# A change to a kernel

A Trainium2 kernel in Tile. Each change is traced through the code before it is run; then its result is given, and at the end why.

## The inputs

From the reference program:

~~~python
D_MODEL = 1024
BATCH = 1
SEQ = 1024
DEPTH = 2
CTX_LEN = 256
GRID_W = 64
N_MIXERS = 3
MIXER_POOL = 0
MIXER_ATTN = 1
MIXER_RET = 2
POOL_WINDOWS = (2, 4, 8, 16)
POOL_GROUP = D_MODEL // 4
ATTN_HEADS = 8
ATTN_KV_HEADS = 2
ATTN_HEAD_DIM = D_MODEL // ATTN_HEADS
ATTN_GROUP = ATTN_HEADS // ATTN_KV_HEADS
Q_BLOCK = 128
ROPE_THETA = 10000.0
RET_HEADS = 4
RET_DK = D_MODEL // RET_HEADS
RET_DV = 2 * D_MODEL // RET_HEADS
RET_CHUNK = 128
D_FF = 2816
CONV_WIDTH = 3
EPS = 1e-6
kernel_name = 'hybrid_pool_gqa_retention_convffn_dit'
_drawn_inputs = setup_inputs
def setup_inputs(seed: int = 0) -> dict:
    key = jax.random.key(seed)
    ks = jax.random.split(key, 22)
    n_pool, n_attn, n_ret = _layer_counts()
    d = D_MODEL
    def nrm(k, shape):
        return jax.random.normal(k, shape, jnp.float32)
    def w(k, shape, fan_in, gain=1.0):
        return nrm(k, shape) * (gain * fan_in ** -0.5)
    def ones_noise(k, shape):
        return 1.0 + 0.05 * nrm(k, shape)
    decay_base = jnp.asarray(np.log(2.0 ** (5 + np.arange(RET_HEADS)) - 1.0).astype(np.float32))
    return {
        'x': nrm(ks[0], (BATCH, SEQ, d)),
        'c': nrm(ks[1], (BATCH, d)),
        'ctx': nrm(ks[2], (BATCH, CTX_LEN, d)),
        'c_ctx': nrm(ks[3], (d,)),
        'ada_w': w(ks[4], (DEPTH, d, 6 * d), d, 0.5),
        'ada_b': 0.01 * nrm(ks[5], (DEPTH, 6 * d)),
        'norm_w': ones_noise(ks[6], (DEPTH, 2, d)),
        'pool_w': w(ks[7], (n_pool, 4, POOL_GROUP, POOL_GROUP), POOL_GROUP),
        'pool_b': 0.01 * nrm(ks[8], (n_pool, d)),
        'pool_scale': ones_noise(ks[9], (n_pool, d)),
        'attn_w_qkv': w(ks[10], (n_attn, d, (ATTN_HEADS + 2 * ATTN_KV_HEADS) * ATTN_HEAD_DIM), d),
        'attn_q_gain': ones_noise(ks[11], (n_attn, ATTN_HEAD_DIM)),
        'attn_k_gain': ones_noise(ks[12], (n_attn, ATTN_HEAD_DIM)),
        'attn_w_o': w(ks[13], (n_attn, ATTN_HEADS * ATTN_HEAD_DIM, d), ATTN_HEADS * ATTN_HEAD_DIM),
        'ret_w_in': w(ks[14], (n_ret, d, 2 * RET_HEADS * RET_DK + 2 * RET_HEADS * RET_DV), d),
        'ret_decay_logit': decay_base[None, None, :] + 0.1 * nrm(ks[15], (n_ret, 2, RET_HEADS)),
        'ret_gn_w': ones_noise(ks[16], (n_ret, RET_HEADS * RET_DV)),
        'ret_w_out': w(ks[17], (n_ret, RET_HEADS * RET_DV, d), RET_HEADS * RET_DV),
        'ffn_w_up': w(ks[18], (DEPTH, d, 2 * D_FF), d),
        'ffn_conv_w': w(ks[19], (DEPTH, CONV_WIDTH, 2 * D_FF), CONV_WIDTH),
        'ffn_conv_b': 0.01 * nrm(ks[20], (DEPTH, 2 * D_FF)),
        'ffn_w_down': w(ks[21], (DEPTH, D_FF, d), D_FF),
    }
def setup_inputs(seed=0):
    import zlib
    import numpy as np
    out = dict(_drawn_inputs(seed))
    spreads = {}
    factors = {'ctx': 8.0,
     'c_ctx': 3.441,
     'ada_b': 3.839,
     'pool_b': 8.0,
     'pool_scale': 3.914,
     'attn_q_gain': 8.0,
     'attn_k_gain': 8.0,
     'ffn_conv_b': 8.0}
    for name, (base, spread) in spreads.items():
        noise = np.random.default_rng([zlib.crc32(name.encode()), seed]).standard_normal(out[name].shape)
        drawn = base * np.exp(spread * noise) if base else spread * noise
        out[name] = __import__('jax').numpy.asarray(drawn.astype(out[name].dtype))
    for name, factor in factors.items():
        out[name] = (out[name] * factor).astype(out[name].dtype)
    return out
~~~

## The kernel

This version passes the check below. Parts that the changes do not touch are left out, as marked.

~~~python
from contextlib import ExitStack
import numpy as np
import concourse.bass as bass
import concourse.tile as tile
from concourse import mybir
from concourse.masks import make_identity
from concourse._compat import with_exitstack
F32 = mybir.dt.float32
F32R = mybir.dt.float32r
AF = mybir.ActivationFunctionType
ALU = mybir.AluOpType
AX = mybir.AxisListType
PSUM = bass.MemoryType.PSUM
DRAM = bass.MemoryType.DRAM
P = 128
D = 1024
KT = D // P
LAT = 1024
# ... lines 19 to 21 left out
NLT = LAT // P
# ... lines 23 to 49 left out
def _band_table():
# ... lines 51 to 53 left out
    for g, w in enumerate(WINDOWS):
# ... lines 55 to 66 left out
def backbone(ctx: ExitStack, tc: tile.TileContext, io, out: bass.AP):
# ... lines 68 to 71 left out
    dram = ctx.enter_context(tc.tile_pool(name="dram", bufs=1, space=DRAM))
    x2_d = dram.tile([LAT, D], F32, name="x2_d")
# ... lines 74 to 93 left out
    def at(kb, *shape, r=False):
        n, o = int(np.prod(shape)), int(round(kb * 1024))
        key = o, n, r
        if key not in placed:
            placed[key] = nc.alloc_sbuf_tensor_at(
                f"a{o}_{n}{'r' if r else ''}", [P, n], F32R if r else F32, offset=arena0 + o).ap()
        v = placed[key]
        if len(shape) == 2:
            v = v.rearrange("p (a b) -> p a b", b=shape[1])
        elif len(shape) == 3:
            v = v.rearrange("p (a b c) -> p a b c", b=shape[1], c=shape[2])
        return v
# ... lines 106 to 113 left out
    tm_lat, tm_ctx = at(TM, NLT, D), at(TM + 4 * NLT, NT - NLT, D)
    def tm(i, *cut):
        v = tm_lat[:, i] if i < NLT else tm_ctx[:, i - NLT]
        return v[:, cut[0] : cut[1]] if cut else v
    def tm_pair(i):
        return tm_lat[:, i : i + 2] if i < NLT else tm_ctx
# ... lines 120 to 125 left out
    def split(hi, lo, src, lo_eng=None):
        nc.scalar.copy(hi, src)
        (lo_eng or nc.gpsimd).tensor_tensor(out=lo, in0=src, in1=hi.bitcast(F32), op=ALU.subtract)
# ... lines 129 to 144 left out
    def on(t, *fns):
        for fn in fns:
            todo.append((t, len(todo), fn))
# ... lines 148 to 164 left out
    for i in range(NT):
        src = x_in[i * P : (i + 1) * P] if i < NLT else ctx_in[(i - NLT) * P : (i - NLT + 1) * P]
        nc.sync.dma_start(tm(i), src)
# ... lines 168 to 189 left out
    def queue(key, kb, fn):
        loads.append((tenant.get(kb), fn))
        tenant[kb] = key
    def pump(key=None):
        used.add(key)
        while loads and loads[0][0] in used:
            loads.pop(0)[1]()
    def queue_ada(n, kb):
        def fn():
            u, k = units0[n // KT], n % KT
            loaded[n] = at(kb, D)
            nc.sync.dma_start(loaded[n], ada_w[0, k * P : (k + 1) * P, u * D : (u + 1) * D])
        queue(n, kb, fn)
# ... lines 203 to 231 left out
    def ada_mm(n):
        wt, k, ps = loaded.pop(n), n % KT, bank(7)[:, 0:256]
# ... lines 234 to 242 left out
    def ada_row(row=None):
        row = arow0() if row is None else row
        nc.vector.tensor_copy(row, bank(7)[:, 0:256])
        arows.append(row)
    arows = []
    def ada_turn(u, pt):
        ptv = turned_rows(arows.pop(), pt)
# ... lines 250 to 259 left out
    def square(i, out_, on_act):
        if on_act:
            nc.scalar.activation(out_, tm(i), AF.Square, accum_out=ss[:, i : i + 1])
        else:
            nc.vector.scalar_tensor_tensor(
                out=out_, in0=tm(i), scalar=1.0, in1=tm(i), op0=ALU.mult, op1=ALU.mult, accum_out=ss[:, i : i + 1])
    def rstd_of(a, b):
        rstd_from(ss[:, a:b], D, mm_[:, a:b], rs[:, a:b], tt_[:, a:b])
    def make_bands():
        nc.gpsimd.memset(ys.items[0][0:1], 0.0)
        nc.scalar.copy(zero, ys.items[0][0:1, 0:512])
        o = 0
        for v in (1, 2):
            eng = nc.vector if v == 1 else nc.gpsimd
            eng.tensor_copy(bands[v], bands[0])
            for g, w in enumerate(WINDOWS):
# ... lines 276 to 280 left out
    def scale_band(i):
        v = 1 if i in (0, NLT) else 2 if i in (NLT - 1, NT - 1) else 0
        nc.vector.tensor_scalar(out=scaled[i], in0=bands[v], scalar1=rs[:, i : i + 1], scalar2=1.0,
                                op0=ALU.mult, op1=ALU.mult)
    def window(kt, o, n):
# ... lines 286 to 291 left out
        for i in tiles:
            first = i * P - w // 2 + 1
            a, b = max(first, o), min(i * P + P + w // 2, o + n)
            if a < b:
                parts.append((i, a, b, BOFF[g] - first))
        ps = one()
        nc.tensor.matmul(ps[:, 0:n], zero[:, 0:P], zero[:, 0:n], start=True, stop=False)
        for q, (i, a, b, sh) in enumerate(parts):
            nc.tensor.matmul(ps[:, a - o : b - o], tm(i, kt * P, (kt + 1) * P), scaled[i][:, a + sh : b + sh],
                             start=False, stop=q == len(parts) - 1)
        hi, lo = (d[:, o : o + n] for d in dts[kt])
        split(hi, lo, ps[:, 0:n], nc.vector)
    def fold_scale(s, kt):
        g, b = divmod(kt, 2)
        hi, lo, a = pwl[s][0][:, g, b], pwl[s][1][:, g, b], mod[:, 0, 1, s, kt : kt + 1]
        nc.scalar.activation(hi, pwr[:, g, b], AF.Copy, scale=a)
        nc.vector.scalar_tensor_tensor(out=lo, in0=pwr[:, g, b], scalar=a, in1=hi.bitcast(F32),
                                       op0=ALU.mult, op1=ALU.subtract)
# ... lines 310 to 313 left out
    def spread(dst, col):
# ... lines 315 to 318 left out
        for c, b in ((0, 4), (512, 5)):
            nc.tensor.matmul(bank(b), ones_t, y[:, c : c + 512], start=True, stop=True)
            nc.scalar.copy(dst[:, c : c + 512], bank(b))
    def mix(i):
        s = int(i >= NLT)
        ps = pairs()
        for g in range(4):
            for b in range(2):
                hi, lo = (d[:, i * P : (i + 1) * P] for d in dts[2 * g + b])
                mm3(ps[:, g * 256 : (g + 1) * 256], hi, lo, pwl[s][0][:, g, b], pwl[s][1][:, g, b], b == 0, b == 1)
        mixps[i] = ps
    mixps = {}
    def mix_out(i, eng):
        y = ys()
        nc.vector.tensor_tensor(out=y, in0=mixps.pop(i), in1=mixrow[int(i >= NLT)], op=ALU.mult)
        eng.tensor_tensor(out=tm(i), in0=tm(i), in1=y, op=ALU.add)
    zs = at(152, KT, 32)
    def shift_a():
        nc.gpsimd.memset(zs, 0.0)
        for s in range(2):
            sh = mod[:, 0, 0, s]
            for g, w in enumerate(WINDOWS):
# ... lines 341 to 343 left out
            nc.vector.tensor_tensor(out=zs[:, :, s], in0=zs[:, :, s], in1=sh, op=ALU.subtract)
# ... lines 345 to 356 left out
    def add_bias(i, eng):
        eng.tensor_tensor(out=tm(i), in0=tm(i), in1=brow[int(i >= NLT)], op=ALU.add)
    def square2(i):
        square(i, xh2[i], True)
    def norm2(i):
        nc.vector.tensor_scalar(out=xh2[i], in0=tm(i), scalar1=rs[:, i : i + 1], scalar2=None, op0=ALU.mult)
# ... lines 363 to 390 left out
    for q, u in enumerate(units0[:5]):
# ... lines 392 to 408 left out
    for n, i in enumerate(range(NT)):
# ... lines 410 to 414 left out
        on(t, lambda i=i: add_bias(i, nc.gpsimd if i >= NLT else nc.vector))
# ... lines 416 to 424 left out
    T3 = 0.648
# ... lines 426 to 428 left out
    class Ffn:
# ... lines 430 to 445 left out
        def split_up(self, j, half):
            split(*self.wups[half], self.raw.pop((j, half)).rearrange("p (k f) -> p k f", k=KT))
# ... lines 448 to 452 left out
        def split_down(self, j, slot=None):
            sl = slot or self.wdns()
            split(*sl[0], self.raw.pop((j, 2)))
            if self.ctx_fold is not None:
                split(*sl[1], self.ctx_fold)
# ... lines 458 to 462 left out
        def unit(self, j, i, half):
            gh, gl = self.g[j]
            wh, wl = self.wd[j][int(i >= NLT)]
# ... lines 466 to 469 left out
            y = tm(i, c, c + 512)
# ... lines 471 to 475 left out
        def taps(self, j, half, a, b):
# ... lines 477 to 479 left out
            def tap(t, lo, hi, d):
                nc.vector.scalar_tensor_tensor(
                    out=c[:, lo:hi], in0=ps_up(half, lo + d, hi - lo), scalar=cv[:, t, f : f + 1],
                    in1=c[:, lo:hi], op0=ALU.mult, op1=ALU.add)
# ... lines 484 to 489 left out
        def gate_ops(self, j, a, b):
            c0, c1 = (c[:, a:b] for c in self.cs)
            gh, gl = (g[:, a:b] for g in self.g[j])
            def product():
                nc.vector.tensor_tensor(out=c0, in0=c0, in1=c1, op=ALU.mult)
                nc.scalar.copy(gh, c0)
            return [product, lambda: nc.vector.tensor_tensor(out=gl, in0=c0, in1=gh.bitcast(F32), op=ALU.subtract)]
# ... lines 497 to 511 left out
        def block(self, j, steps, acts, units, lag):
            done = 0
            for si, s in enumerate(steps):
                self.up(*s)
                for a in acts.get(si, ()):
# ... lines 517 to 521 left out
        def steady(self, j, steps, units, lag, pops, side, single):
# ... lines 523 to 525 left out
            def add(si, fn):
                acts.setdefault(si, []).append(fn)
# ... lines 528 to 534 left out
            used = 1 + max(si for si, st_ in enumerate(steps) if st_[0] == 0)
            add(max(mid + 8, used), lambda: self.split_up(j + 1, 0))
            def conv_a():
                ops = self.conv_all(j, 0)
                gap = max(1, (n - mid - 4) // (len(ops) + 1))
                for q, op in enumerate(ops):
# ... lines 541 to 544 left out
            for p in pops:
                add(p, lambda: side and side.pop(0)())
# ... lines 547 to 557 left out
    def play(pe, acts):
        acts = sorted(acts, key=lambda a: a[0])
        t = n = 0
        for dur, fn in pe:
# ... lines 562 to 564 left out
            fn()
            t += dur
        for _, fn in acts[n:]:
            fn()
    def span(pe):
        return sum(d for d, _ in pe)
    def ups(f, half, o):
        n = next(n for a, n in f.chunks if a == o)
        return [(T3 * n / 512, lambda k=k: f.up(half, o, n, k)) for k in range(KT)]
    def unit_items(f, us):
        return [(T3, lambda u=u: f.unit(*u)) for u in us]
    def zip_items(a, b):
        return [x for p in zip(a, b) for x in p]
    def conv_acts(f, j, half, a, b, t):
        tp_ = f.taps(j, half, a, b)
        r = [(t, lambda: f.ident(j, half, a, b)), (t + 0.7, tp_[0]), (t + 1.3, tp_[1])]
        if half == 0:
            r.append((t + 2.0, lambda: f.silu(a, b)))
# ... lines 583 to 591 left out
    for n, (j, p) in enumerate(((0, 2), (1, 0), (1, 1), (1, 2))):
# ... lines 593 to 600 left out
    for _, _, fn in sorted(todo, key=lambda e: e[:2]):
        fn()
    def turn_h2(o, n, kt, banks):
# ... lines 604 to 609 left out
        hi, lo = (h[:, kt] for h in h2[o])
# ... lines 611 to 615 left out
        nc.scalar.activation(hi, pt[:, 0:n], AF.Identity, scale=sc, bias=sh)
        eng = nc.vector if kt % 2 else nc.gpsimd
        eng.tensor_tensor(out=lo, in0=f, in1=hi.bitcast(F32), op=ALU.subtract)
# ... lines 619 to 635 left out
    for n, item in enumerate(order):
# ... lines 637 to 639 left out
        if n % KT == KT - 1:
            ends.append(span(pe) + 0.1)
    acts = [(2, lambda: rstd_of(4, NLT))] + [(3, lambda i=i: norm2(i)) for i in range(4, NLT)]
    acts += [(8, lambda: rstd_of(NLT, NT))] + [(9, lambda i=i: norm2(i)) for i in range(NLT, NT)]
# ... lines 644 to 660 left out
    def ada_op(n):
# ... lines 662 to 664 left out
        for s in range(streams):
# ... lines 666 to 674 left out
            ops.append(op)
# ... lines 676 to 678 left out
    def ada_reduce(u, streams):
# ... lines 680 to 682 left out
        def add_up():
            ps = f0.small()[:, 0:256]
            for s, acc in enumerate(av):
# ... lines 686 to 701 left out
        if u in rows:
            ops.append(lambda: to_row(mod[:, 1, u, 0], 1, rows[u], f0.small(), av[0][:, 256 : 256 + P]))
# ... lines 704 to 715 left out
    xh_, xf_ = at(104, D), at(108, D)
# ... lines 717 to 720 left out
    vlat, vc = at(TM + 32, NLT, KVH * HD), at(156, NT - NLT, KVH * HD)
# ... lines 722 to 727 left out
    def wq_split(cg, q, eng=None):
        hi, lo = (w[:, 2 * q : 2 * q + 2] for w in wq[cg])
        split(hi, lo, wraws.pop((cg, q)), eng)
    def stream(i):
        return int(i >= NLT)
    def norm_a(i, xh):
        nc.scalar.activation(xh, tm(i), AF.Square, accum_out=st[:, 0, i : i + 1])
        rstd_a(st[:, 0, i : i + 1], D, st[:, 2, i : i + 1])
    def norm_b(i, xh):
        rstd_b(st[:, 0, i : i + 1], D, *(st[:, q, i : i + 1] for q in range(1, 4)))
        nc.scalar.activation(xh, tm(i), AF.Copy, scale=st[:, 2, i : i + 1])
# ... lines 739 to 751 left out
    def turn_tile(i, l, sub, xh, f, hi, lo, banks, on_act=False):
        for hf in range(2):
            turn_half(i, l, sub, hf, xh, f, banks(), on_act)
        split(hi, lo, f.rearrange("p (k t) -> p k t", k=KT))
    def prep_a(i):
        if i < NLT:
            nc.sync.dma_start(x2_d[i * P : (i + 1) * P], tm(i))
        norm_a(i, xh_)
    def rope_in(i):
        nc.sync.dma_start(css[i % 2].rearrange("p a b -> p (a b)"), io["rope"][i * P : (i + 1) * P])
    def prep_s(i):
        norm_b(i, xh_)
    def prep_b(i, hf, pt, on_act=False):
        turn_half(i, 1, 0, hf, xh_, xf_, pt, on_act)
        if hf:
            split(*h1s[i % 2], xf_.rearrange("p (k t) -> p k t", k=KT), None if i else nc.vector)
# ... lines 768 to 770 left out
    def project(i, cg, bank_=None):
# ... lines 772 to 775 left out
        def mm(k):
            if not k:
                ps.append(mmb() if bank_ is None else bank_)
            mm3(ps[0], hh[:, k], hlo[:, k], wh[:, k], wl[:, k], k == 0, k == KT - 1)
        def evac():
            if cg < 2:
                nc.scalar.copy(qk[:, 4 * cg : 4 * cg + 4].rearrange("p h d -> p (h d)"), ps[0])
            else:
                nc.scalar.copy(qk[:, HEADS:NH].rearrange("p h d -> p (h d)"), ps[0][:, 0:256])
                nc.scalar.copy(vlat[:, i] if i < NLT else vc[:, i - NLT], ps[0][:, 256:512])
        return [(T3, lambda k=k: mm(k)) for k in range(KT)] + [(0, evac)]
    def shape_qk(i, which, part):
        lat = i < NLT
# ... lines 789 to 791 left out
        qv, tmp = qk[:, h0:h1], (qtmp7 if i == NLT - 1 and which == "q" else qtmp)[:, h0:h1]
# ... lines 793 to 798 left out
        if part == 1:
            rstd_b(h_[:, 0], HD, *(h_[:, q] for q in range(1, 4)))
            (nc.gpsimd if i == NLT - 1 and which == "q" else nc.vector).tensor_tensor(out=qv, in0=qv, in1=h_[:, 2, :, None].broadcast_to([P, nh, HD]), op=ALU.mult)
# ... lines 802 to 808 left out
    def rope_ops(i, which):
        late = i == NLT - 1 and which == "q"
# ... lines 811 to 826 left out
        return [sines, step(x2b, cosv, ALU.mult), step(x1b, cosv, ALU.mult),
                step(x1b, tv[:, 1], ALU.subtract), step(x2b, tv[:, 0], ALU.add)]
    def turn_q(i, banks, halves=(0, 1)):
        for hf in halves:
# ... lines 831 to 833 left out
            nc.scalar.copy(tm(i, hf * 512, (hf + 1) * 512), pt)
    def turn_k(i, pt=None):
# ... lines 836 to 839 left out
        split(kth[:, :, i * P : (i + 1) * P], ktl[:, :, i * P : (i + 1) * P], kv_, nc.vector)
# ... lines 841 to 844 left out
    def shape_acts(i, which, *times):
        return [(t, lambda p=p: shape_qk(i, which, p)) for p, t in enumerate(times[: 3 if i < NLT else 2])]
# ... lines 847 to 851 left out
    acts = (conv_acts(f0, last, 0, co, co + CTX, 7.9) + conv_acts(f0, last, 0, 0, ce, 9.7)
            + conv_acts(f0, last, 1, co, co + CTX, 13.1) + [(15, lambda: f0.gate(last, co, co + CTX))]
            + conv_acts(f0, last, 1, 0, ce, 24.2) + [(26.7, lambda: f0.gate(last, 0, ce))]
            + conv_acts(f0, last, 0, ce, LAT, 34.6))
    acts += [(0, lambda: f0.split_up(last, 1)),
             (1, lambda: f0.fold(last)), (11.5, lambda: f0.split_down(last, (hl(132, D), hl(140, D))))]
    acts += [(t, lambda q=q: wq_load(2, q)) for q, t in enumerate((0.6, 1.1, 3, 12))]
    acts += [(t, lambda q=q: wq_split(2, q)) for q, t in enumerate((24.2, 25.5, 28, 30))]
    acts += [(t, lambda q=q: wq_load(0, q)) for q, t in enumerate((28.3, 30.3, 32, 33))]
# ... lines 861 to 867 left out
    acts = conv_acts(f0, last, 1, ce, LAT, 0) + [(2.2, lambda: f0.gate(last, ce, LAT))]
    acts += [(10.1, lambda: prep_a(0)), (15.3, lambda: prep_s(0))]
    acts += [(t, lambda q=q: wq_split(0, q)) for q, t in enumerate((0.5, 1.5, 7, 8.5))]
    acts += [(t, lambda q=q: wq_load(1, q)) for q, t in enumerate((3, 5, 9, 10))]
    acts += [(t, lambda q=q: wq_split(1, q)) for q, t in enumerate((17.1, 18, 19, 20))]
    acts += shape_acts(8, "k", 19.4, 21.8, 22) + [(19.4, lambda: prep_a(1)), (22.4, lambda: prep_s(1))]
    acts += [(17, lambda: rope_in(0))]
    base = span(pe)
    acts += shape_acts(9, "k", base + 0.3, base + 2, 0)
    for i in range(NLT - 1):
# ... lines 878 to 880 left out
        if i == 0:
            body.insert(5, (0.2, lambda: turn_k(8)))
# ... lines 883 to 888 left out
        if i + 2 < NLT:
            acts += [(base + 7.2, lambda i=i: prep_a(i + 2)), (base + 10.5, lambda i=i: prep_s(i + 2))]
        end = base + span(body)
        acts += shape_acts(i, "q", *(end + 0.1, end + 1.5, end + (13 if i < NLT - 2 else 14)))
        body += [(0.2, lambda i=i: turn_k(i))]
        pe += body
        base += span(body)
    NHG = HEADS // KVH
    NU = NLT * KVH
# ... lines 898 to 905 left out
    def q_split(u):
        i, kv = divmod(u, KVH)
        qh, ql = qsp1 if u == 1 else qsp[u % 2]
        split(qh, ql, tm(i, kv * 512, (kv + 1) * 512).rearrange("p (h t) -> p h t", h=NHG))
# ... lines 910 to 930 left out
    def turn_p(n):
# ... lines 932 to 936 left out
        split(*turned[n], pt, nc.vector)
    def pv(n):
        u, k = divmod(n, NT)
        i, kv = divmod(u, KVH)
        ph, pl = turned.pop(n)
        mm3(bank(7), vh[:, k, kv * HD : (kv + 1) * HD], vl[:, k, kv * HD : (kv + 1) * HD], ph, pl, k == 0, k == NT - 1)
        if k == NT - 1:
            nc.scalar.copy(tm(i, kv * 512, (kv + 1) * 512), bank(7))
    wos = {}
    def wo_load(k):
        wos[k] = woraw()
        nc.sync.dma_start(wos[k], io["attn_w_o"][0, k * P : (k + 1) * P])
    def wo_split(k):
        split(woh[:, k], wol[:, k], wos.pop(k))
    def v_split(a, b, src):
        split(vh[:, a:b], vl[:, a:b], src, nc.vector)
    LOOK = 3
    TS, TT = 2.5 * T3, 0.44
    i7 = NLT - 1
    p70, p71 = project(i7, 0), project(i7, 1, bank(7))
    pe += project(i7, 2) + [(0.9, lambda: turn_q(i7 - 2, ptb))] + p70 + p71[:3] + [(0.2, lambda: turn_k(i7, ptb()))] + p71[3:]
    ahead = [(0, h) for h in range(NHG)] + [(1, 0), (1, 1)]
    for n, e in enumerate(ahead):
        t = span(pe) + TS
        pe += [(TS, lambda e=e: score(*e))]
        acts += [(t - 0.1, lambda e=e: soft_max(*e))]
        if n < 5:
            acts += [(t, lambda e=e: soft_exp(*e)), (t + 2.4, lambda e=e: soft_div(*e))]
    acts += shape_acts(i7, "k", base + 5.3, base + 6.5, base + 7)
    acts += [(base + 6, lambda: q_split(0)), (base + 11.5, lambda: q_split(1)), (base + 7.5, lambda: v_split(0, NLT, vlat)),
             (base + 14.1, lambda: v_split(NLT, NT, vc)), (base + 16.7, lambda: shape_qk(i7, "q", 0))]
    pe += [(TT, lambda n=n: turn_p(n)) for n in range(LOOK)]
    play(pe, acts)
    osp = [hl(96, KT, P), hl(140, KT, P)]
    grow, g2r, xr = at(104, D), at(128, D), at(148, D)
    def out_split(i):
        split(*osp[i % 2], tm(i).rearrange("p (h t) -> p h t", h=KT))
    def xr_load(i):
        nc.sync.dma_start(xr, x2_d[i * P : (i + 1) * P])
    def out_begin():
        row_in(grow, 2)
        out_split(0)
        xr_load(0)
        nc.scalar.activation(st[:, 3, 0:1], eps, AF.Sqrt)
    heads = {7: 1, 0: 2, 2: 3, 5: 0}
    NTOT = NU * NT
    pend = [ahead[5]]
    side = {n: lambda i=i, hf=hf: turn_q(i, ptb, (hf,)) for n, i, hf in ((1, i7 - 1, 0), (3, i7 - 1, 1), (16, i7, 0), (19, i7, 1))}
    side[NTOT - NT] = out_begin
    side.update(zip((4, 6, 7, 9, 11, 13), [lambda: shape_qk(i7, "q", 1)] + rope_ops(i7, "q")))
    for n in range(NTOT):
        u, k = divmod(n, NT)
        if n + LOOK < NTOT:
            turn_p(n + LOOK)
        new = []
        if k in heads:
            h = heads[k]
            us = u + (2 if h < 2 else 1)
            if us < NU:
                score(us, h)
                new.append((us, h))
        pv(n)
        for e in pend:
            soft_exp(*e)
        divs, pend = pend, []
        for e in new:
            soft_max(*e)
        for e in divs:
            soft_div(*e)
        pend = new
        if k == 0 and u + 2 < NU:
            q_split(u + 2)
        if n in side:
            side[n]()
        if u >= 2 and k == 1 and u - 2 < KT:
            wo_load(u - 2)
        if u >= 2 and k == 7 and u - 2 < KT:
            wo_split(u - 2)
    h3 = {0: (at(112, KT, 512, r=True), at(0, KT, 512, r=True)), 512: (at(16, KT, 512, r=True), at(152, KT, 512, r=True))}
    xh_ = at(132, D)
    mmb = Ring(bank(b) for b in (0, 1, 2, 3))
    tp = Ring(bank(b) for b in (4, 5, 6, 7))
    def out_half(i, half):
        oh, ol = osp[i % 2]
        ps = mmb()
        c = half * 512
        for k in range(KT):
            mm3(ps, oh[:, k], ol[:, k], woh[:, k, c : c + 512], wol[:, k, c : c + 512], k == 0, k == KT - 1)
# ... lines 1025 to 1043 stand in the diff
    vsum, rsum = at(144, 512), at(146, 512)
    cs1 = (at(188, LAT), at(192, LAT))
    tfs = [at(40 + 16 * m, HK, 512) for m in range(4)]
    tsp = [(at(32 + 16 * m, HK, 512, r=True), at(40 + 16 * m, HK, 512, r=True)) for m in range(4)]
    feat = tm_lat.rearrange("p i (k t) -> p i k t", k=KT)
    xs = {1: tuple(h[:, :HK] for h in h3[0]), 2: tuple(h[:, HK:] for h in h3[0]), 3: tuple(h[:, HK:] for h in h3[512]),
          5: tsp[0], 6: tsp[1], 7: tsp[2], 4: tsp[3]}
    wraw = {}
    def w_load(j):
        for part in range(2):
            wraw[j, part] = raws().rearrange("p (k f) -> p k f", k=KT)
            c = part * DFF + j * P
            nc.sync.dma_start(wraw[j, part], w_up1[:, :, c : c + P])
    def sf_of(j):
        return sf_early if j == 1 else sf_late
    def gate_of(j):
        return gate_early[j] if j < 2 else gate_w[j % 2]
    def w_sums(j):
        g, v = wraw[j, 0], wraw[j, 1]
        sf = sf_of(j)
        a11, a12, a21, a22 = g[:, :HK], g[:, HK:], v[:, :HK], v[:, HK:]
        def op(o, x, y, f):
            return lambda: nc.gpsimd.tensor_tensor(out=sf[o], in0=x, in1=y, op=f)
        return [op(0, a21, a22, ALU.add), op(1, sf[0], a11, ALU.subtract), op(2, a11, a21, ALU.subtract),
                op(3, a12, sf[1], ALU.subtract)]
    def w_split(j, which):
        if which == 5:
            split(*gate_of(j), wraw[j, 0])
        else:
            split(*sum_w[j % 2][which], sf_of(j)[which] if which < 4 else wraw[j, 1][:, HK:])
    def banks_of(j):
        g = 2 * (j % 2)
        return {1: g, 2: g, 6: 6, 5: 6, 3: g + 1, 7: 4, 4: 4}
    def product(j, p):
        gw = gate_of(j)
        wh, wl = {1: tuple(w[:, :HK] for w in gw), 2: tuple(w[:, HK:] for w in gw), 3: sum_w[j % 2][3],
                  4: sum_w[j % 2][4], 5: sum_w[j % 2][0], 6: sum_w[j % 2][1], 7: sum_w[j % 2][2]}[p]
        xhi, xlo = xs[p]
        ps, first = bank(banks_of(j)[p]), p in (1, 6, 3, 7)
        def mm(k):
            mm3(ps, wh[:, k], wl[:, k], xhi[:, k], xlo[:, k], first and not k, k == HK - 1, True)
        return [(T3, lambda k=k: mm(k)) for k in range(HK)]
    def plain(half, o):
        wh, wl = (gate_early[0], value_early)[half]
        ps = bank((0, 4)[half] + o // 512)
        return [(T3, lambda k=k: mm3(ps, wh[:, k], wl[:, k], h3[o][0][:, k], h3[o][1][:, k], not k, k == KT - 1))
                for k in range(KT)]
    def plus(out_, ps, other):
        nc.vector.tensor_tensor(out=out_, in0=ps, in1=other, op=ALU.add)
    def up_acts(j, end):
        b = banks_of(j)
        b0, b1, bx, b2, b3 = (bank(n) for n in (b[1], b[3], 6, 4, 5))
        cv = conv[1]
        def ident(half):
            f = half * NJ + j
            src = psum[:, b[1] * 512 : (b[1] + 2) * 512] if half == 0 else psum[:, 4 * 512 : 6 * 512]
            nc.scalar.activation(cs1[half], src, AF.Identity, scale=cv[:, 1, f : f + 1], bias=cv[:, 3, f : f + 1])
        def tap(half, t):
            f = half * NJ + j
            o = (b[1] if half == 0 else 4) * 512
            d = t - 1
            lo, hi = max(0, -d), min(LAT, LAT - d)
            c = cs1[half]
            nc.vector.scalar_tensor_tensor(
                out=c[:, lo:hi], in0=psum[:, o + lo + d : o + hi + d], scalar=cv[:, t, f : f + 1], in1=c[:, lo:hi],
                op0=ALU.mult, op1=ALU.add)
        def conv_of(t12, t21, tg):
            return [
                (t12 + 0.8, lambda: ident(0)), (t12 + 1.8, lambda: tap(0, 0)), (t12 + 2.8, lambda: tap(0, 2)),
                (t12 + 3.8, lambda: nc.scalar.activation(cs1[0], cs1[0], AF.Silu)),
                (t21 + 0.9, lambda: ident(1)), (t21 + 1.9, lambda: tap(1, 0)), (t21 + 2.9, lambda: tap(1, 2)),
                (tg, lambda: nc.vector.tensor_tensor(out=cs1[1], in0=cs1[0], in1=cs1[1], op=ALU.mult)),
                (tg + 1.3, lambda: nc.sync.dma_start(g_d[j], cs1[1])),
            ]
        if not j:
            t12, t21 = end[0, "gate"] - 0.75, end[0, "value"] - 0.85
            return conv_of(t12, t21, t21 + 4.1)
        t12 = max(end[j, 3], end[j, 5] + 0.75) + 0.05
        t21 = max(end[j, 4] + 0.05, t12 + 2.85)
        tg = max(t21 + 4.1, end.get((j + 1, 6), 0) + 0.1 if j > 1 else 0)
        return [
            (end[j, 1], lambda: nc.scalar.copy(s1c[j % 2], b0)),
            (end[j, 6], lambda: plus(vsum, bx, s1c[j % 2])),
            (end[j, 5], lambda: plus(rsum, bx, s1c[j % 2])),
            (end[j, 7], lambda: plus(b3, b2, rsum)),
# ... lines 1129 to 1153 stand in the diff
        b11, b12 = feat[:, 0:4, :HK][:, q], feat[:, 4:8, :HK][:, q]
        b21, b22 = feat[:, 0:4, HK:][:, q], feat[:, 4:8, HK:][:, q]
        x, y = ((b12, b11), (b22, view[0]), (b22, b12), (b21, view[1]))[m]
        for n in range(3 if part == 0 else 1):
            eng.tensor_tensor(out=view[m][:, n], in0=x[:, n], in1=y[:, n], op=ALU.subtract)
    def t_hi(m, part):
        q = slice(0, 384) if part == 0 else slice(384, 512)
# ... lines 1161 to 1173 stand in the diff
    end[0, "value"] = end[0, 4] = span(pe)
# ... lines 1175 to 1187 stand in the diff
        t = end[j - 2, 4] if j > 1 else 10
        for q in range(4):
            acts.append((t + 0.3 + 0.01 * q, lambda j=j, q=q: w_sums(j)[q]()))
        for q, which in enumerate((5, 1, 0, 2, 3, 4) if j > 1 else (1, 0, 2, 3, 4)):
            acts.append((t + 4.4 + 0.6 * q, lambda j=j, which=which: w_split(j, which)))
        if j + 1 < NJ and j > 1:
            acts.append((t + 0.1, lambda j=j: w_load(j + 1)))
    GROUPS = ((0, 1, 2), (3, 4, 5), (6, 7))
    BANKS = {0: (0, 1), 1: (6, 7), 2: (2, 3), 3: (4, 5), 4: (0, 1), 5: (6, 7), 6: (2, 3), 7: (4, 5)}
    seq = [(g, f) for g in range(len(GROUPS)) for f in range(NJ)]
    wd_raw = raws
    wd_sp = Ring([hl(16, D), hl(96, D), hl(152, D)] + [hl(o, D) for o in (32, 40, 48)])
    g_raw = Ring(at(o, 384) for o in (184, 186, 204, 206))
    g_sp = Ring((at(o, 384, r=True), at(o + 1.5, 384, r=True)) for o in (136, 196, 104, 56, 60))
    x_in3, stage = Ring(at(o, D) for o in (64, 68, 72)), Ring(at(o, D) for o in (76, 80, 84))
    dn_raw, dn = {}, {}
    def dn_load(n):
        if n < len(seq):
            g, f = seq[n]
            t0, m = GROUPS[g][0] * P, len(GROUPS[g]) * P
            w, u = wd_raw(), g_raw()[:, 0:m]
            nc.sync.dma_start(w, io["ffn_w_down"][1, f * P : (f + 1) * P])
            nc.sync.dma_start(u, g_d[f][:, t0 : t0 + m])
            dn_raw[n] = w, u
    def dn_split(n):
        if n < len(seq):
            w, u = dn_raw.pop(n)
            ws, gs = wd_sp(), tuple(x[:, 0 : u.shape[1]] for x in g_sp())
            split(*gs, u, nc.vector)
            split(*ws, w)
            dn[n] = ws, gs
    def dn_mm(n, a, half):
        (wh, wl), (gh, gl) = dn[n]
        g, f = seq[n]
        i, c = GROUPS[g][a], half * 512
        mm3(bank(BANKS[i][half]), gh[:, a * P : (a + 1) * P], gl[:, a * P : (a + 1) * P], wh[:, c : c + 512],
            wl[:, c : c + 512], f == 0, f == NJ - 1)
    xin, outs = {}, {}
    def x_get(i):
        xin[i], outs[i] = x_in3(), stage()
        nc.sync.dma_start(xin[i], x2_d[i * P : (i + 1) * P])
    def dn_out(i, half):
        c = half * 512
        o = outs[i][:, c : c + 512]
        nc.vector.tensor_tensor(out=o, in0=bank(BANKS[i][half]), in1=g2r[:, c : c + 512], op=ALU.mult)
        nc.vector.tensor_tensor(out=o, in0=o, in1=xin[i][:, c : c + 512], op=ALU.add)
        nc.sync.dma_start(out[0, i * P : (i + 1) * P, c : c + 512], o)
    base = span(pe)
    early = end[NJ - 2, 4]
    acts += [(early + 0.1 + 0.02 * n, lambda n=n: dn_load(n)) for n in range(4)]
    acts += [(early + 6 + 3.2 * n, lambda n=n: dn_split(n)) for n in range(2)]
    acts += [(early + 6.1 + 3.2 * n, lambda n=n: dn_load(n + 4)) for n in range(2)]
    acts += [(base - 1, lambda: dn_split(2)), (base - 0.9, lambda: dn_load(6)), (base - 3, lambda: row_in(g2r, 3))]
    t = base
    AHEAD = 3
    for g, tiles in enumerate(GROUPS):
        m = len(tiles)
        tail = 2 if g < len(GROUPS) - 1 else 4
# ... lines 1246 to 1254 stand in the diff
        for n in range(g * NJ + NJ - tail, g * NJ + NJ):
            acts.append((t + 1.36 * (n % NJ - NJ + tail), lambda n=n: (dn_split(n + AHEAD), dn_load(n + AHEAD + 4))))
        for a, i in enumerate(tiles):
            for half in range(2):
                for n in range(g * NJ + NJ - tail, g * NJ + NJ):
                    pe.append((T3, lambda n=n, a=a, half=half: dn_mm(n, a, half)))
                t = span(pe)
                acts.append((t + 0.05, lambda i=i, half=half: dn_out(i, half)))
    play(pe, acts)
def ada_b_rows(io, l):
    return io["ada_b"][l].rearrange("(k p) -> k p", p=P)
_INS = ["x", "c", "ctx", "c_ctx", "ada_w", "ada_b", "norm_w", "pool_w", "pool_b", "pool_scale",
        "attn_w_qkv", "attn_q_gain", "attn_k_gain", "attn_w_o",
        "ffn_w_up", "ffn_conv_w", "ffn_conv_b", "ffn_w_down"]
def kernel(**inputs):
    import concourse.bacc as bacc
    from concourse.bass_utils import run_bass_kernel_spmd
    nc = bacc.Bacc("TRN2", target_bir_lowering=False, num_devices=1, dynamic_dma_scratch_size=1024)
    given = {n: np.ascontiguousarray(inputs[n]) for n in _INS}
    given["rope"] = _rope_table()
    given["band"] = _band_table()
    arrays, io = {}, {}
    for name, a in given.items():
        arrays[f"in_{name}_dram"] = a
        io[name] = nc.dram_tensor(f"in_{name}_dram", a.shape, mybir.dt.from_np(a.dtype), kind="ExternalInput").ap()
    out = nc.dram_tensor("out_0_dram", (1, LAT, D), F32, kind="ExternalOutput").ap()
    with tile.TileContext(nc, schedule_with_timeline_sim=True) as tc:
        backbone(tc, io, out)
    r = run_bass_kernel_spmd(nc, [arrays], core_ids=[0])
    return r.results[0]["out_0_dram"]
~~~

## The check

Each version is built for the chip and then run in the instruction-level simulator with its race detector on. The run must end, and the outputs must be finite and agree with the reference within bounds. A version can fail by a data race, a semaphore race, a deadlock, NaN or inf, wrong values, a read of memory that it has not written, or a refusal by the build. The simulator fills memory that was never written with NaN and refuses most reads of bytes that still belong to an earlier tile. Tile gives a tile its slot at its first write; tiles of one tag take their slots in the order in which the code first writes them, while other ready work may be reordered; a deadlock over slots is found when the kernel is built.

## Change 1, to the kernel above

~~~diff
--- before.py
+++ after.py
@@ -1025,19 +1025,25 @@
         v = tm(i, c, c + 512)
         nc.vector.tensor_tensor(out=v, in0=ps, in1=grow[:, c : c + 512], op=ALU.mult)
         nc.vector.tensor_tensor(out=v, in0=v, in1=xr[:, c : c + 512], op=ALU.add)
+    late_lo = []
     def turn3(i):
         f = tm(i)
         for hf in range(2):
             turn_half(i, 1, 1, hf, xh_, f, tp())
         hi, lo = (h[:, :, (i % 4) * P : (i % 4 + 1) * P] for h in h3[i // 4 * 512])
-        split(hi, lo, f.rearrange("p (k t) -> p k t", k=KT), nc.vector if i == NLT - 1 else None)
+        if i == NLT - 2:
+            late_lo.append(lambda: nc.vector.tensor_tensor(
+                out=lo, in0=f.rearrange("p (k t) -> p k t", k=KT), in1=hi.bitcast(F32), op=ALU.subtract))
+            nc.scalar.copy(hi, f.rearrange("p (k t) -> p k t", k=KT))
+        else:
+            split(hi, lo, f.rearrange("p (k t) -> p k t", k=KT), nc.vector if i == NLT - 1 else None)
     HK = KT // 2
     g_d = dram.tile([NJ, P, LAT], F32, name="g_d")
     w_up1 = io["ffn_w_up"][1].rearrange("(k p) f -> p k f", p=P)
     raws = Ring(at(o, D) for o in (168, 172, 208, 212))
     sf_early, sf_late = ([at(o, HK, P) for o in q] for q in ((204, 206, 184, 186), (128, 130, 108, 110)))
     gate_w = [hl(16, KT, P), hl(152, KT, P)]
-    gate_early = [tuple(at(o, KT, P, r=True) for o in q) for q in ((108, 128), (136, 104))]
+    gate_early = [tuple(at(o, KT, P, r=True) for o in q) for q in ((108, 128), (136, 168))]
     value_early = hl(96, KT, P)
     sum_w = [[hl(o, HK, P) for o in (96, 100, 104, 136, 196)], [hl(o, HK, P) for o in (200, 148, 132, 180, 176)]]
     s1c = [at(140, 512), at(142, 512)]
@@ -1129,25 +1135,6 @@
             (t12, lambda: plus(b1, b1, rsum)),
             (t21, lambda: plus(b2, b2, vsum)),
         ] + conv_of(t12, t21, tg)
-    w_load(0)
-    w_load(1)
-    first_w = {3: [lambda: w_split(0, 5)]}
-    for i in range(NLT):
-        if i + 1 < NLT:
-            out_split(i + 1)
-        out_half(i, 0)
-        if i:
-            turn3(i - 1)
-        out_half(i, 1)
-        if i + 1 < NLT:
-            xr_load(i + 1)
-        nc.sync.dma_start(x2_d[i * P : (i + 1) * P], tm(i))
-        norm_a(i, xh_)
-        norm_b(i, xh_)
-        for fn in first_w.get(i, ()):
-            fn()
-        if i == NLT - 2:
-            split(*value_early, wraw[0, 1])
     def t_op(m, part, eng):
         q = slice(0, 3) if part == 0 else slice(3, 4)
         view = [t.rearrange("p k (q t) -> p q k t", t=P)[:, q] for t in tfs]
@@ -1161,13 +1148,34 @@
         nc.scalar.copy(tsp[m][0][:, :, q], tfs[m][:, :, q])
     def t_lo(m, eng):
         eng.tensor_tensor(out=tsp[m][1], in0=tfs[m], in1=tsp[m][0].bitcast(F32), op=ALU.subtract)
+    w_load(0)
+    w_load(1)
+    for i in range(NLT):
+        if i + 1 < NLT:
+            out_split(i + 1)
+        out_half(i, 0)
+        if i:
+            turn3(i - 1)
+        out_half(i, 1)
+        if i + 1 < NLT:
+            xr_load(i + 1)
+        nc.sync.dma_start(x2_d[i * P : (i + 1) * P], tm(i))
+        norm_a(i, xh_)
+        if i == NLT - 1:
+            late_lo.pop()()
+        norm_b(i, xh_)
+        if i in (2, 4):
+            w_split(i // 2 - 1, 5)
+        if i == NLT - 2:
+            split(*value_early, wraw[0, 1])
     order = [(1, p) for p in (6, 5, 7, 3, 4)] + [(j, p) for j in range(2, NJ) for p in (1, 6, 2, 5, 7, 3, 4)]
     end = {}
-    pe = plain(0, 0) + plain(1, 0)
-    pe.insert(12, (0.9, lambda: turn3(NLT - 1)))
-    for j, p in ((1, 1), (1, 2)):
-        pe += product(j, p)
-        end[j, p] = span(pe)
+    pe = plain(0, 0) + product(1, 1)
+    end[1, 1] = span(pe)
+    pe += plain(1, 0)
+    pe.insert(9, (0.9, lambda: turn3(NLT - 1)))
+    pe += product(1, 2)
+    end[1, 2] = span(pe)
     pe += plain(0, 512)
     end[0, "gate"] = span(pe)
     pe += plain(1, 512)
@@ -1175,13 +1183,12 @@
     for j, p in order:
         pe += product(j, p)
         end[j, p] = span(pe)
-    acts = [(0, lambda: w_split(1, 5)), (0.1, lambda: t_op(2, 0, nc.gpsimd)), (0.2, lambda: t_op(0, 0, nc.vector)),
-            (0.3, lambda: t_op(1, 0, nc.vector)), (4, lambda: t_hi(0, 0)), (6, lambda: t_hi(1, 0)), (6.1, lambda: t_op(3, 0, nc.gpsimd))]
-    acts += [(9.2 + 0.1 * n, lambda m=m: t_op(m, 1, nc.vector)) for n, m in enumerate((0, 1, 2, 3))]
-    acts += [(9.6, lambda: t_hi(1, 1)), (9.7, lambda: t_hi(0, 1)), (9.8, lambda: t_hi(2, 0)), (9.9, lambda: t_hi(2, 1)),
-             (10, lambda: t_hi(3, 0)), (10.1, lambda: t_hi(3, 1)), (10.2, lambda: t_lo(1, nc.vector)),
-             (10.3, lambda: t_lo(0, nc.vector)), (10.4, lambda: t_lo(2, nc.vector)), (10.5, lambda: t_lo(3, nc.vector)),
-             (11, lambda: w_load(2))]
+    acts = [(4 + 0.01 * m, lambda m=m: t_op(m, 0, nc.vector)) for m in (0,)]
+    acts += [(8 + 0.01 * n, fn) for n, fn in enumerate(
+        [lambda m=m: t_op(m, 0, nc.vector) for m in (1, 2, 3)] + [lambda m=m: t_op(m, 1, nc.vector) for m in range(4)]
+        + [lambda m=m: t_hi(m, 0) for m in (1, 0)] + [lambda m=m: t_hi(m, 1) for m in (1, 0)] + [lambda m=m: t_lo(m, nc.vector) for m in (1, 0)]
+        + [lambda m=m, q=q: t_hi(m, q) for m in (2, 3) for q in range(2)] + [lambda m=m: t_lo(m, nc.vector) for m in (2, 3)]
+        + [lambda: w_load(2)])]
     for j in range(NJ):
         acts += up_acts(j, end)
     for j in range(1, NJ):
@@ -1246,9 +1253,12 @@
         for f in range(NJ - tail):
             n = g * NJ + f
             acts.append((t, lambda n=n: (dn_split(n + AHEAD), dn_load(n + AHEAD + 4))))
-            for a in range(m):
+            todo_ = [(n, a) for a in range(m)]
+            if n < 2:
+                todo_ = [(n, 0), (n, 1)] + [(q, 2) for q in range(2) if n == 1]
+            for q, a in todo_:
                 for half in range(2):
-                    pe.append((T3, lambda n=n, a=a, half=half: dn_mm(n, a, half)))
+                    pe.append((T3, lambda q=q, a=a, half=half: dn_mm(q, a, half)))
             t = span(pe)
             if f == 4:
                 acts += [(t, lambda i=i: x_get(i)) for i in tiles]
~~~

### Trace

1. Hunks in order.
 - Hunk 1: `turn3(6)` splits its work. `hi` is copied on ScalarE, and `lo` is deferred through `late_lo`. `gate_early[1]` changes from (136, 104) to (136, 168).
 - Hunk 2: the `w_load(0)`, `w_load(1)` and tile loop block is removed from its old place.
 - Hunk 3: the block returns after `t_lo`, with `w_split(0, 5)` at i=2, `w_split(1, 5)` at i=4 and `late_lo.pop()()` at i=7. The `pe` order becomes plain(0,0), product(1,1), plain(1,0), product(1,2), with `pe.insert(9, ...)`.
 - Hunk 4: the startup acts are rebuilt. Most sit at 8 + 0.01n, and `w_load(2)` is the last of them.
 - Hunk 5: for n < 2 the down projection postpones tile 2 of group 0.

2. Deferred `lo`. For i=6 the slice is `h3[512]`, columns 256 to 384. The list receives one lambda, during trip i=7, because `turn3(i - 1)` runs there. The pop follows in the same trip, after `norm_a(7)`, so the list holds exactly one entry. The lambda binds `f`, `hi` and `lo` of that call. tm(6) is not rewritten between: of the `tm` tiles, trip 7 writes only tm(7) after that call. The operands are two SBUF inputs and an F32R output on VectorE, the form that `split` uses. The first reader of this `lo` is plain(0, 512), emitted much later. This place is sound.

3. Moved block. `t_op`, `t_hi` and `t_lo` are only definitions, so placing them before the loop emits nothing. `w_split(0, 5)` reads `wraw[0, 0]` and `w_split(1, 5)` reads `wraw[1, 0]`. Both loads are emitted before the loop. The trip numbers give 2//2-1=0 and 4//2-1=1, as intended.

4. What lies at 168? `raws = Ring(at(o, D) for o in (168, 172, 208, 212))`, 4 KiB a slot. `w_load(0)` takes 168 and 172, and `w_load(1)` takes 208 and 212. `gate_early[1][1] = at(168, KT, P, r=True)` is 1024 fp32 words, 4 KiB, so it covers exactly the slot of `wraw[0, 0]`. Does writing it at i=4 harm `wraw[0, 0]`? Its only gate reader is `w_split(0, 5)` at i=2 (j=0 has no `w_sums`, whose loop starts at j=1). At i=4 the slot is dead. The value raw `wraw[0, 1]` at 172 survives until i=6. The write is therefore fine; the end of the new tenant's life remains to be checked.

5. Who takes slot 168 next? The third use of the ring is `w_load(2)`, whose first part receives 168 and second part 172, with a DMA into each. Its time: the list has 3 + 4 + 2 + 2 + 2 + 4 + 2 = 19 entries ahead of it, so it stands at 8.19.

6. Who reads `gate_early[1]` last? `gate_of(1)` returns it, and `product` uses it for p=1 (`w[:, :HK]`) and p=2 (`w[:, HK:]`). Times of `pe`: plain(0,0) takes 8 x 0.648 = 5.18. product(1,1) adds 2.59, plus the inserted 0.9, giving 8.68. plain(1,0) adds 5.18, giving 13.86. product(1,2) runs from 13.86 to 16.45. `play` sorts acts by time and emits them as t advances; its inner lines 562 to 564 are left out, but t grows by `dur` and the acts list is walked in order. The gap between 8.19 and 13.86 is over eight items wide, so no choice of comparison there moves the load behind product(1,2).

7. Consequence. In program order, bytes 168 to 172 KiB receive `w_up1` columns of unit 2, and then product(1,2) reads them as `wl[:, k]`, k=0..3, that is blocks 4 to 7 of the overwritten buffer. Tile orders accesses in the order written: the DMA waits for earlier readers and product(1,2) waits for the DMA. That is orderly, so no race follows. The content is wrong, though: instead of the small residual of unit 1's gate weights, `wl` holds full-size gate weights of unit 2. mm3 is a three-product hi/lo scheme (its body is left out), so an entire foreign product of weights and features is added in bank 2. In the old code the `lo` part stood at 104, not in the ring, so the load at 11 did no such thing.

8. Placement of the insert: `pe.insert(9, ...)` is applied after `end[1, 1] = span(pe)`. Index 8 is product(1,1) k=0, index 9 is `turn3(7)`, and 10 to 12 are k=1..3. `end[1, 1]` was recorded as 12 x 0.648 = 7.776, while k=3 is now at t = 11 x 0.648 + 0.9 = 8.028. The act `(end[j, 1], lambda: nc.scalar.copy(s1c[j % 2], b0))` reads bank 2 (`banks_of(1)[1]` is 2). If `play` emits due acts before the item at t, the copy comes ahead of k=3 and `s1c[1]` lacks a quarter of the contraction. `vsum` and `rsum` for j=1 both add `s1c[1]`, so this too would be a finite error. It depends on the omitted comparison, unlike step 6. The Trainium skill's PSUM page permits a synchronised read of a partial sum, so that read alone is no hardware fault.

9. Banks around the insert. `tp` has been called 14 times before `turn3(7)`, so it takes banks 6 and 7. At that point bank 0 holds plain(0,0) and bank 2 holds product(1,1); plain(1,0) opens bank 4 afterwards. No group is cleared by another's first matmul. Product(1,2) continues in bank 2 with `first` false, and no other matmul uses bank 2 between.

10. Startup acts. `t_op(0, 0)` at 4 reads tiles 0 to 2 and 4 to 6 of `feat`, and `turn3(7)` is not needed for them. The part 1 calls read tiles 3 and 7 and stand from 8.03 on, after `turn3(7)` at 5.83. `t_op(1, ..)` uses view[0], written by m=0; `t_op(3, ..)` uses view[1], written by m=1, in list order. `t_lo(1)` and `t_lo(0)` follow both their `t_hi` parts, and the same holds for 2 and 3. First consumers are products 6, 5, 7 and 4, much later.

11. Down projection. n=0 emits tiles 0 and 1; n=1 emits (1,0), (1,1), (0,2), (1,2). Bank pair (2, 3) for tile 2 starts with f=0, then f=1, so start flags stay right. `dn[0]` must survive through n=1: its `wd_sp` slot returns at the 7th split and its `g_sp` slot at the 6th (n=5). At n=1 splits reach only 4. Groups 1 and 2 have n of 22 or more and are untouched.

12. Weighing. Step 7 is certain under every schedule: one of 22 hidden units of the second block gets a gate product polluted at full size, over the rows and columns the Strassen combination feeds. All values stay finite because the DMA brings real weights, and the accesses are ordered. Step 8 would add a similar error. A builder objection to F32 data under an F32R view is possible but rests on nothing printed. The forecast is a run that ends with finite outputs away from the reference.

Verdict before the run: it gives wrong values (chance of passing: 4 in 100).

### Result

The version read memory that it had not written, or went out of bounds.

~~~text
RuntimeError: Attempt to read data for sbuf tensor a172032_1024r_10820 (id: 177) accessed memory that's potentially conflicting with
  - a172032_1024_93 (line 98, id: 25)
~~~

## Trying a fix

Steps 5 to 7 found it: 172032 is 168 x 1024, so `a172032_1024r` is `gate_early[1][1]`, and `a172032_1024` is the raw slot `w_load(2)` refills before product(1,2). The load must follow that product. Step 8's early `end[1, 1]` is mended too.

~~~diff
--- before.py
+++ after.py
@@ -1172,7 +1172,7 @@
     end = {}
     pe = plain(0, 0) + product(1, 1)
+    pe.insert(9, (0.9, lambda: turn3(NLT - 1)))
     end[1, 1] = span(pe)
     pe += plain(1, 0)
-    pe.insert(9, (0.9, lambda: turn3(NLT - 1)))
     pe += product(1, 2)
     end[1, 2] = span(pe)
@@ -1189,5 +1189,6 @@
         + [lambda m=m: t_hi(m, 0) for m in (1, 0)] + [lambda m=m: t_hi(m, 1) for m in (1, 0)] + [lambda m=m: t_lo(m, nc.vector) for m in (1, 0)]
         + [lambda m=m, q=q: t_hi(m, q) for m in (2, 3) for q in range(2)] + [lambda m=m: t_lo(m, nc.vector) for m in (2, 3)]
-        + [lambda: w_load(2)])]
+        )]
+    acts.append((end[1, 2] + 0.05, lambda: w_load(2)))
     for j in range(NJ):
         acts += up_acts(j, end)
~~~

The load of unit 2 now stands near 16.5, after product(1,2) has read both gate halves, and before `w_load(3)` and `w_sums(2)` near 27, so the ring order stays. The copy of bank 2 stands at 8.68, after the last block of product(1,1) and before product(1,2). What remains is a tenant in left-out code at 136 or 168 KiB during trip 4, or a fault in the early splits that this one hid; both look unlikely. Chance of passing: 85 in 100.

The patched version passed the check.

The run confirms that the patched version passes as a whole; it was not run on a chip. The patch cures the fault: `w_load(2)` follows product(1,2), the last reader of both halves of `gate_early[1]`. The load is now emitted near 16.5, later than the 11 at which the kernel before the change emitted it. Moving the low half to bytes outside the ring would be another place. The moved `pe.insert` was not tested alone, so step 8's fault is not proven; whether `play` would have copied early rests on left-out lines.

## Why change 1 failed

The case is decided by the check's rule that most reads of bytes that still belong to another tile are refused, and this matmul read is one of those refused. It applies here because `at` keys on `r`: one offset and size under F32 and under F32R give two tensors over the same 4 KiB. Before the change the low half stood at 104, outside `raws`, so `w_load(2)` at 11 could not take its bytes. A chip would be harmed too (not run): by the code, the low factor would hold gate weights of unit 2.

The trace in hindsight. Steps 4 to 7 reach the cause with correct numbers. The false step is 12, prepared by step 7: "a run that ends with finite outputs". It assumed that the simulator would execute the foreign read and let the comparison judge it. The refusal named in the check's description stops the run before any value is compared, so the failure is a refused read and not wrong values.

Step 8 recounts correctly: `end[1, 1]` is 7.776 while the last k starts at 8.028, because the insert follows the record. The patched version moves the record behind the insert together with the cure of the load, and the failing run stopped at the refused read. Whether the copy into `s1c[1]` really preceded the last k therefore stays unsettled, and so does its effect on values. The counts in steps 9 to 11 hold.

To carry over. When an operand is moved onto a slot of a load ring under another name, place the ring's next load against the operand's last reader. If the load comes first, expect the ownership check, which refuses most such reads, to refuse the read before wrong values can be compared.
